# A change to a kernel

A Trainium2 kernel in raw Bass for eight cores. Each change is traced through the code before it is run; then its result is given, and at the end why.

## The inputs

From the reference program:

~~~python
D_MODEL = 1024
BATCH = 8
SEQ = 2048
DEPTH = 4
DEC_BATCH = 128
DEC_SEQ = 8
PAST_LEN = 16384
PAGE_SIZE = 128
POOL_WINDOWS = (2, 4, 8, 16)
N_POOL_GROUPS = len(POOL_WINDOWS)
POOL_GROUP_DIM = D_MODEL // 8
WIDTH_A = N_POOL_GROUPS * POOL_GROUP_DIM
POOL_BUF = max(POOL_WINDOWS) - 1
CHUNK = 128
N_SGU_HEADS = 8
SGU_HEAD_DIM = D_MODEL // N_SGU_HEADS
WIDTH_B = N_SGU_HEADS * SGU_HEAD_DIM
D_FF = 4 * D_MODEL
D_IN = WIDTH_A + 2 * WIDTH_B + 2 * D_MODEL
EPS = 1e-6
kernel_name = "pool_sgu_gated_hybrid_step"
def setup_inputs(seed: int = 0) -> dict:
    key = jax.random.key(seed)
    ks = jax.random.split(key, 24)
    f32 = jnp.float32
    def nrm(k, shape, scale):
        return jax.random.normal(k, shape, f32) * scale
    return {
        "x_prompt": nrm(ks[0], (BATCH, SEQ, D_MODEL), 1.0),
        "x_sample": nrm(ks[1], (DEC_BATCH, DEC_SEQ, D_MODEL), 1.0),
        "state_pool": nrm(ks[2], (DEPTH, DEC_BATCH, POOL_BUF, WIDTH_A), 1.0),
        "w_in": nrm(ks[3], (DEPTH, D_MODEL, D_IN), D_MODEL ** -0.5),
        "w_pool_grp": nrm(ks[4], (DEPTH, N_POOL_GROUPS, POOL_GROUP_DIM, POOL_GROUP_DIM), POOL_GROUP_DIM ** -0.5),
        "pool_scale": 1.0 + nrm(ks[5], (DEPTH, WIDTH_A), 0.1),
        "w_spatial": nrm(ks[6], (DEPTH, N_SGU_HEADS, CHUNK, CHUNK), 0.1),
        "b_spatial": 1.0 + nrm(ks[7], (DEPTH, N_SGU_HEADS, CHUNK), 0.1),
        "ln_v_g": 1.0 + nrm(ks[8], (DEPTH, WIDTH_B), 0.05),
        "ln_v_b": nrm(ks[9], (DEPTH, WIDTH_B), 0.02),
        "w_branch_a": nrm(ks[10], (DEPTH, WIDTH_A, D_MODEL), WIDTH_A ** -0.5),
        "w_branch_b": nrm(ks[11], (DEPTH, WIDTH_B, D_MODEL), WIDTH_B ** -0.5),
        "w_out": nrm(ks[12], (DEPTH, D_MODEL, D_MODEL), D_MODEL ** -0.5),
        "w_up": nrm(ks[13], (DEPTH, D_MODEL, D_FF), D_MODEL ** -0.5),
        "w_down": nrm(ks[14], (DEPTH, D_FF, D_MODEL), D_FF ** -0.5),
        "g_pre_mix": 1.0 + nrm(ks[15], (DEPTH, D_MODEL), 0.05),
        "g_post_mix": 1.0 + nrm(ks[16], (DEPTH, D_MODEL), 0.05),
        "g_pre_ffn": 1.0 + nrm(ks[17], (DEPTH, D_MODEL), 0.05),
        "g_post_ffn": 1.0 + nrm(ks[18], (DEPTH, D_MODEL), 0.05),
    }
~~~

## The kernel

This version passes the check below. Parts that the changes do not touch are left out, as marked.

~~~python
import numpy as np
from contextlib import ExitStack
import concourse.bass as bass
import concourse.mybir as mybir
from concourse.bass_utils import run_bass_kernel_spmd
F32 = mybir.dt.float32
BF16 = mybir.dt.bfloat16
I32 = mybir.dt.int32
AF = mybir.ActivationFunctionType
ALU = mybir.AluOpType
D = 1024
DIN = 4608
DFF = 4096
DEPTH = 4
NCORES = 8
SEQ = 2048
EPS = 1e-6
NTOK = SEQ + 128
TM = 768
B_TOK = [0, 768, 1536]
B_NT = [6, 6, 5]
B_NPR = [768, 768, 512]
C_A, C_U, C_V, C_GA, C_GB = 0, 512, 1536, 2560, 3584
NSLOT = 4
NSG = 5
NX = 3
NH = 5
ROT = 7
B_T, B_AUX = 6, 7
LAG = 12
AW = 896
LD = 16
NPHASE = 6 * DEPTH
LAST = NPHASE - 1
def is_ffn(p):
    return p % 6 >= 3
def blk(p):
    return p % 3
def mixno(p):
    return (p // 6) * 3 + p % 3
def nt(p):
    return B_NT[blk(p)]
def tiles_before(p):
    return (p // 3) * 17 + 6 * (p % 3)
def half_before(m):
    return (m // 3) * 17 + 6 * (m % 3)
def subs(p):
    return [(0, 384), (384, 128 * nt(p) - 384)]
def h_serial(p, i):
    return 17 + tiles_before(p) + i
def h_needed(p, i):
    return tiles_before(p) + i
def v_of(p, idx):
    return divmod(idx, nt(p))
def order(p):
    n = nt(p)
    out = []
    if is_ffn(p):
        out += [("up", i) for i in range(64)]
        for half in range(2):
            by_tile = p == LAST and half == 1
            for ks in range(2 if by_tile else 4):
                out += [("dn", half * n + i, ks) for i in range(n)]
            if by_tile:
                out += [("dn", n + i, ks) for i in range(n) for ks in (2, 3)]
        return out
    first = [("a", i) for i in range(8)]
    second = [("v", i) for i in range(2 * n)]
    out += second + first if p == 0 else first + second
    for k in range(16):
        out.append(("u", k))
        if k >= LAG:
            out.append(("sp", k - LAG))
        if k >= 8 and blk(p) == 0:
            out.append(("mg", k - 8))
    for k in range(18):
        if k < 16:
            out.append(("ga", k))
        if k >= 2:
            out.append(("ba", k - 2))
        if 16 - LAG + k < 16:
            out.append(("sp", 16 - LAG + k))
    for k in range(18):
        if k < 16:
            out.append(("gb", k))
        if k >= 2:
            out.append(("bb", k - 2))
    out += [("out", i) for i in range(2 * n)]
    return out
ORDER = [order(p) for p in range(NPHASE)]
PACE = {"a": 1.3, "v": 1.7, "u": 1.3, "sp": 0.0, "mg": 0.0, "ga": 0.4, "ba": 0.0, "gb": 1.3, "bb": 1.3, "out": 0.0,
        "up": 1.3, "dn": 0.6}
def steps_of(p):
    if p == 0:
        return 27
    n = nt(p - 1)
    if not is_ffn(p - 1):
        return n + 2 + 5 + 2 * (n - 1) + 4
    if p - 1 >= NPHASE - 3:
        return n + 2 + 3 + 2 * (n - 1) + 1
    return n + 2 + 6 + 2 * (n - 1) + 4 + n
def pace(g):
    if g[0] == "u" and g[1] >= LAG - 2:
        return 0.3
    return PACE[g[0]]
def spread(p, count, end=1.0):
    w = [pace(g) for g in ORDER[p]]
    total, acc, at, out = sum(w) * end, 0.0, 0, []
    for x in w:
        acc += x
        upto = min(count, int(count * acc / total + 1e-6))
        out.append(range(at, upto))
        at = upto
    if at < count:
        out[-1] = range(out[-1].start, count)
    return out
STEPS = [spread(p, steps_of(p), 0.9 if is_ffn(p) else 1.0) for p in range(NPHASE)]
def prep_layer(p):
    if p == 0:
        return 0
    return p // 6 + 1 if p % 6 == 5 and p < LAST else None
def prep_at(p):
    n = len(ORDER[p])
    out = [None] * n
    if prep_layer(p) is not None:
        first, pitch = (10, 2) if p == 0 else (16, 7)
        for k in range(10):
            out[first + pitch * k] = k
    return out
PREP = [prep_at(p) for p in range(NPHASE)]
BANK = {}
BEFORE = {}
def plan_banks():
    users = [None] * ROT
    users[B_T] = (0, "T", 16)
    b = 0
    for p in range(NPHASE):
        for g in ORDER[p]:
            if g[0] == "dn" and g[2] > 0:
                continue
            key = (p, g[0], g[1])
            if p == 0 and b == B_T:
                b = 0
            BANK[key] = b
            BEFORE[key] = users[b]
            users[b] = key
            b = (b + 1) % ROT
plan_banks()
def slab_order(p):
    if is_ffn(p):
        return [("up", s) for s in range(8)] + [("dn", s) for s in range(8)]
    a = ["a", "v0", "v1"] if p else ["v0", "v1", "a"]
    return [(x, 0) for x in a + ["u0", "u1", "ga0", "ba", "ga1", "gb0", "bb0", "gb1", "bb1", "out0", "out1"]]
SLABS = []
SLAB = {}
for _p in range(NPHASE):
    for _name in slab_order(_p):
        SLAB[(_p, *_name)] = len(SLABS)
        SLABS.append((_p, *_name))
def build():
    nc = bass.Bass("TRN2", target_bir_lowering=False)
    def din(name, shape):
        return nc.dram_tensor(name, shape, F32, kind="ExternalInput").ap()
    def dout(name, shape):
        return nc.dram_tensor(name, shape, F32, kind="ExternalOutput").ap()
    xp = din("xp", [SEQ, D])
    xs = din("xs", [128, D])
    sp_in = din("sp", [DEPTH, 240, 512])
    w_in = din("w_in", [DEPTH, D, DIN])
    w_pg = din("w_pg", [DEPTH, 4, 128, 128])
    pool_scale = din("pool_scale", [DEPTH, 512])
    w_sp = din("w_sp", [DEPTH, 8, 128, 128])
    b_sp = din("b_sp", [DEPTH, 1024])
    ln_g = din("ln_g", [DEPTH, 1024])
    ln_b = din("ln_b", [DEPTH, 1024])
    w_ba = din("w_ba", [DEPTH, 512, D])
# ... lines 177 to 180 left out
    g_pre_mix, g_post_mix, g_pre_ffn, g_post_ffn = [
        din(n, [DEPTH, D]) for n in ("g_pre_mix", "g_post_mix", "g_pre_ffn", "g_post_ffn")]
    c_ident = din("c_ident", [128, 128])
    c_tril = din("c_tril", [128, 128])
    c_bmask = din("c_bmask", [128, 128])
# ... lines 186 to 192 left out
    w_mg = nc.dram_tensor("w_mg", [DEPTH, 128, 4096], BF16, kind="Internal").ap()
    with ExitStack() as es:
        def sb(name, shape, dt):
            return es.enter_context(nc.sbuf_tensor(name, shape, dt))
        def sem(name):
            return es.enter_context(nc.semaphore(name))
        hT = sb("hT", [128, 8, NTOK], BF16)
        R = sb("R", [128, 32 * TM], BF16)
# ... lines 201 to 225 left out
        ident = sb("ident", [128, 128], F32)
        ident16 = sb("ident16", [128, 128], BF16)
        trilT = sb("trilT", [128, 128], F32)
        bmask = sb("bmask", [128, 128], F32)
# ... lines 230 to 247 left out
        ps = [es.enter_context(nc.psum_tensor(f"ps{i}", [128, 512], F32)) for i in range(8)]
# ... lines 249 to 271 left out
        post_in, pre_in = sem("post_in"), sem("pre_in")
        const_in, id_in, id16_in, rep_in, pst_in = (
            sem("const_in"), sem("id_in"), sem("id16_in"), sem("rep_in"), sem("pst_in"))
        wsp_in, bsb_in, bb_in, wpg_in = sem("wsp_in"), sem("bsb_in"), sem("bb_in"), sem("wpg_in")
        stg_in, lng_in, lnb_in = sem("stg_in"), sem("lng_in"), sem("lnb_in")
# ... lines 277 to 305 left out
        def act_a_count(p, idx):
            m = mixno(p)
            before = 24 * (m // 3) + 8 * (m % 3) + 8 * (m // 3)
            return before + idx + 1 + (2 * max(0, idx - 3) if blk(p) == 2 else 0)
        def slab_freed(k):
            p, name, s = SLABS[k]
            m, n = mixno(p), nt(p)
            if name == "up":
                return pe_done["up"], 64 * m + 8 * s + 8
            v = 2 * half_before(m)
            if name == "dn":
                half, ks = divmod(s, 4)
                return (pe_dnk, 6 * m + 3 * half + ks + 1) if ks < 3 else (pe_done["dn"], v + n * (half + 1))
            return {
                "a": (pe_done["a"], 8 * m + 8),
                "v0": (pe_done["v"], v + n),
                "v1": (pe_done["v"], v + 2 * n),
                "u0": (pe_done["u"], 16 * m + 8),
                "u1": (pe_done["u"], 16 * m + 16),
                "ga0": (pe_done["ga"], 16 * m + 8),
                "ga1": (pe_done["ga"], 16 * m + 16),
                "ba": (pe_done["ba"], 16 * m + 16),
                "gb0": (pe_done["gb"], 16 * m + 8),
                "gb1": (pe_done["gb"], 16 * m + 16),
                "bb0": (pe_done["bb"], 16 * m + 8),
                "bb1": (pe_done["bb"], 16 * m + 16),
                "out0": (pe_done["out"], v + n),
                "out1": (pe_done["out"], v + 2 * n),
            }[name]
        def slab_view(k):
            p, name, _ = SLABS[k]
            t = wslot[k % NSLOT]
            if name == "ba":
                return t[:, :].rearrange("p (k n) -> p k n", k=4)
            return t[:, :].rearrange("p (k n) -> p k n", k=8)
        def slab_source(k):
            p, name, s = SLABS[k]
            l = p // 6
            if name == "up":
                w, c0 = w_up[l], 512 * s
            elif name == "dn":
                w, c0 = w_down[l, 1024 * (s % 4):1024 * (s % 4 + 1), :], 512 * (s // 4)
            elif name == "ba" and blk(p):
                return w_mg[l].rearrange("p (k n) -> p k n", k=4)
            elif name == "ba":
                return w_ba[l].rearrange("(k p) n -> p k n", p=128)
            elif name[:2] == "bb":
                w, c0 = w_bb[l], 512 * int(name[-1])
            elif name[:3] == "out":
                w, c0 = w_out[l], 512 * int(name[-1])
            elif name == "a":
                w, c0 = w_in[l], C_A
            else:
                w, c0 = w_in[l], {"v": C_V, "u": C_U, "ga": C_GA, "gb": C_GB}[name[:-1]] + 512 * int(name[-1])
            return w.rearrange("(k p) n -> p k n", p=128)[:, :, c0:c0 + 512]
        def x_src(tile):
            return xs if tile == 16 else xp[128 * tile:128 * (tile + 1), :]
        def x_dst(tile):
            return ys if tile == 16 else yp[128 * tile:128 * (tile + 1), :]
        def tile_no(p, i):
            return 6 * blk(p) + i
        def lngcol(l, c):
            return pcB[:, l * 8 + c:l * 8 + c + 1]
        def pscol(l, g):
            return pcB[:, 32 + l * 4 + g:32 + l * 4 + g + 1]
        def sample_seqs(g, npr):
            return aext[:, g, LD + npr:LD + npr + 368].rearrange("p (q r) -> p q r", r=23)
        def hT_wait(e, serial):
            if serial < 6:
                e.wait_ge(dve_hT, serial + 1)
            elif serial < 17:
                e.wait_ge(act_hT, serial - 6 + 1)
            else:
                e.wait_ge(hT_in[serial % 17], 16 * (serial // 17))
        def htok_free(e, serial):
            old = serial - NH
            if old >= 17:
                e.wait_ge(hT_in[old % 17], 16 * (old // 17))
            elif old >= 0:
                e.wait_ge(pe_T, old + 1)
        def kind0(p):
            return not is_ffn(p)
        def part(q, s, part_name):
            n = nt(q)
            base = n + 2
            if part_name == "sq":
                return s if s < n else None
            if part_name == "rs":
                return 0 if s == n + 1 else None
            if part_name == "rs2":
                return 0 if not kind0(q) and s == base + 6 + 2 * (n - 1) + 2 else None
            if part_name == "h" and not kind0(q):
                first, pitch = base + 6 + 2 * (n - 1) + 3, 1
            else:
                first, pitch = base + {"p1": 0, "p2": 3, "st": 6, "h": 5}[part_name], 2
            i, off = divmod(s - first, pitch)
            return i if off == 0 and 0 <= i < n else None
        def makes_h(q):
            return q < NPHASE - 3
        def init_part(s, part_name):
            first1, first2 = {"sq": (0, 14), "rs": (7, 20), "h": (8, 21), "t": (9, 22)}[part_name]
            if part_name == "rs":
                return {first1: 0, first2: 1}.get(s)
            if first1 <= s < first1 + 6:
                return 6 + s - first1
            if first2 <= s < first2 + 5:
                return 12 + s - first2
            return None
        def tensor_program(pe):
            n_aux = [0]
            n_auxw = [0]
            def transpose_h(serial):
                q = serial % NH
                pv = ps[B_T][:, :].bitcast(BF16).rearrange("p (c t) -> p c t", c=8)
                if serial > 0:
                    hT_wait(pe, serial - 1)
                pe.wait_ge(dve_h, serial + 1)
                if serial == 0:
                    pe.wait_ge(id16_in, 16)
                last = None
                for c in range(8):
                    last = pe.transpose(out=pv[:, c, :], in_=htok[q][:, c * 128:(c + 1) * 128], identity=ident16[:])
                last.then_inc(pe_T, 1)
            def aux_free():
                if n_aux[0]:
                    pe.wait_ge(dve_aux, n_aux[0])
                n_aux[0] += 1
            def prep(l, k):
                if k == 9:
                    aux_free()
                    pe.wait_ge(wpg_in, 16 * (l + 1))
                    pv = ps[B_AUX][:, 0:256].bitcast(BF16)
                    for gg in range(4):
                        last = pe.transpose(out=pv[:, gg * 128:(gg + 1) * 128], in_=wpg[:, gg, :], identity=ident16[:])
                    last.then_inc(pe_aux, 1)
                    return
                if k == 0:
                    if l == 0:
                        aux_free()
                        pe.wait_ge(pst_in, 32)
                        pe.wait_ge(id_in, 16)
                        pe.transpose(out=ps[B_AUX][:, 0:48], in_=stage[2][0:48, 0:128],
                                     identity=ident[0:48, 0:48]).then_inc(pe_aux, 1)
                    return
                h0 = 4 * ((k - 1) % 2)
                aux_free()
                last = None
                if k <= 2:
                    pe.wait_ge(wsp_in, 16 * (l + 1))
                    for hh in range(4):
                        last = pe.transpose(out=ps[B_AUX][:, hh * 128:(hh + 1) * 128],
                                            in_=stage[0][:, (h0 + hh) * 128:(h0 + hh + 1) * 128], identity=ident[:])
                elif k <= 4:
                    if l == 0:
# ... lines 460 to 472 left out
            def sample_state(l, hh):
                aux_free()
                pe.wait_ge(stg_in, 32 * (l + 1))
                stg = stage[2][:, :].rearrange("p (a f) -> p a f", a=2)
                last = None
                for g in range(4):
                    last = pe.transpose(out=ps[B_AUX][:, g * 128:g * 128 + 120], in_=stg[0:120, hh, g * 128:(g + 1) * 128],
                                        identity=ident[0:120, 0:120])
                last.then_inc(pe_aux, 1)
            def a_outputs(p, which):
# ... lines 483 to 494 left out
                last.then_inc(pe_aux, 1)
            for p in range(NPHASE):
                l, m, n, t0 = p // 6, mixno(p), nt(p), B_TOK[blk(p)]
                sub = subs(p)
# ... lines 499 to 501 left out
                def need_h(i):
                    while hT_seen[0] < i:
                        hT_seen[0] += 1
                        hT_wait(pe, h_needed(p, hT_seen[0]))
                slab_seen = set()
                def slab(name, s=0):
                    k = SLAB[(p, name, s)]
                    if k not in slab_seen:
                        pe.wait_ge(slab_in[k % NSLOT], 16 * (k // NSLOT + 1))
                        slab_seen.add(k)
                    return slab_view(k)
                for pos, g in enumerate(ORDER[p]):
                    kind, idx = g[0], g[1]
                    if kind != "dn" or g[2] == 0:
                        key = (p, kind, idx)
                        bank = ps[BANK[key]]
                        if BEFORE[key] is not None:
                            free_sem, free_val = bank_read(BEFORE[key])
                            pe.wait_ge(free_sem, free_val)
# ... lines 521 to 529 left out
                    elif kind == "v":
                        half, i = v_of(p, idx)
                        if p == 0 and idx == 0:
                            for first in range(4):
                                transpose_h(first)
                        if p == 0 and half == 0 and 0 < i < 3:
                            transpose_h(i + 3)
# ... lines 537 to 620 left out
                    else:
# ... lines 622 to 632 left out
                        elif i == n - 1:
                            last.then_inc(pe_dnk, 1)
                    if samp and not is_ffn(p):
                        if g == ("a", 1) or g == ("a", 3):
                            sample_state(l, idx // 2)
                        if g == ("v", 1) or g == ("v", 5):
                            a_outputs(p, idx // 4)
                    for s in STEPS[p][pos]:
                        if p == 0:
                            serial = init_part(s, "t")
                            if serial is not None:
                                transpose_h(serial)
                    if PREP[p][pos] is not None:
                        prep(prep_layer(p), PREP[p][pos])
        def prep_aux_count(l):
            return 10 + 13 * l
        def scalar_program(act):
            def square0(i, serial_wait=None):
                c = act_c["sq0"]
                if c:
                    act.wait_ge(act_sq0, c)
                act.activation(out=sqj[:, :], in_=oT[:, i, :], func=AF.Square,
                               accum_out=ssq[:, i:i + 1]).then_inc(act_sq0, 1)
                act_c["sq0"] += 1
            act_c = {"sq0": 0}
            def copy_h(serial):
                pv = ps[B_T][:, :].bitcast(BF16).rearrange("p (c t) -> p c t", c=8)
                tile = serial % 17
                act.wait_ge(pe_T, serial + 1)
                act.activation(out=hT[:, :, tile * 128:(tile + 1) * 128], in_=pv, func=AF.Copy).then_inc(act_hT, 1)
            def boundary(q, s):
                tb = tiles_before(q)
                i = part(q, s, "sq")
                if i is not None:
                    if tb + i:
                        act.wait_ge(act_sq, tb + i)
                    if tb and i == 0:
                        act.wait_ge(act_st, min(tb, tiles_before(NPHASE - 3)))
                    if i == 0:
                        act.wait_ge(*bank_read((q, "dn" if is_ffn(q) else "out", 2 * nt(q) - 1)))
                    if q == 0 and i == 0:
                        act.wait_ge(act_sq0, 17)
                    act.activation(out=sqj[:, :], in_=oT[:, i, :], func=AF.Square,
                                   accum_out=ssq[:, i:i + 1]).then_inc(act_sq, 1)
                if not makes_h(q):
                    return
                i = part(q, s, "st")
                if i is not None:
                    act.wait_ge(dve_p2, tb + i + 1)
                    if i:
# ... lines 683 to 685 left out
                    tile = tile_no(q, i)
                    dst = ms[:, tile:tile + 1] if kind0(q) else ssq[:, i:i + 1]
                    act.activation(out=sqj[:, :], in_=oT[:, i, :], func=AF.Square, accum_out=dst).then_inc(act_st, 1)
            def out_free(p, i):
                if p == 0:
                    act.wait_ge(dve_h, 12 + i + 1 if i < 5 else 12)
                    return
                q = p - 1
                if i < nt(q):
                    act.wait_ge(x_out[i], 16 * stores(q, i))
                    if makes_h(q):
                        act.wait_ge(dve_h, h_serial(q, i) + 1)
                        act.wait_ge(act_st, tiles_before(q) + i + 1)
                else:
                    act.wait_ge(x_out[i], 16 * stores(q - 1, i))
            for p in range(NPHASE):
# ... lines 702 to 716 left out
                for pos, g in enumerate(ORDER[p]):
# ... lines 718 to 720 left out
                    if kind == "a":
# ... lines 722 to 736 left out
                        if samp and n0 + N > npr:
# ... lines 738 to 744 left out
                            act.activation(out=stage[1][:, j * 128:(j + 1) * 128], in_=bank[:, o0:o0 + 128],
                                           func=AF.Copy).then_inc(act_a, 1)
                        if idx == 7 and not samp:
                            act.wait_ge(act_a, act_a_count(p, 7))
                            act.wait_ge(act_head, m + 1)
# ... lines 750 to 781 left out
                    elif kind in ("ga", "gb"):
                        N = sub[idx % 2][1]
# ... lines 784 to 805 left out
                    elif kind == "dn" and g[2] == 3:
# ... lines 807 to 812 left out
                        if p == LAST:
# ... lines 814 to 820 left out
                            if half == 1:
# ... lines 822 to 824 left out
                                act.activation(out=rr[:, i:i + 1], in_=rrl[:, i:i + 1], func=AF.Exp,
                                               scale=-0.5).then_inc(act_fr, 1)
                    for s in STEPS[p][pos]:
                        if p == 0:
                            serial = init_part(s, "sq")
                            if serial is not None:
                                i = serial % 6
                                act.wait_ge(x0_in[i], 32 if serial < 12 else 48)
                                square0(i)
                            serial = init_part(s, "t")
                            if serial is not None:
                                copy_h(serial)
                        else:
                            boundary(p - 1, s)
        def stores(q, i):
            return sum(1 for p in range(q + 1) if i < nt(p))
        def vector_program(v):
            own = [0]
            def mark(inst):
                inst.then_inc(dve_own, 1)
                own[0] += 1
                return own[0]
            n_aux = [0]
            def aux_ready():
                n_aux[0] += 1
                v.wait_ge(pe_aux, n_aux[0])
# ... lines 851 to 868 left out
            def newton_free():
                v.wait_ge(dve_own, own[0])
                if rs_n[0]:
                    v.wait_ge(dve_rs, rs_n[0])
            def rsqrt_plain(n):
                newton_free()
                mark(v.tensor_scalar(out=nra[:, 0:n], in0=ssq[:, 0:n], scalar1=1.0 / 1024.0, scalar2=EPS,
                                     op0=ALU.mult, op1=ALU.add))
                newton(n, rr[:, 0:n], dve_rs)
                rs_n[0] += 1
            def eps_term(q):
                n, t0 = nt(q), 6 * blk(q)
                v.wait_ge(act_st, tiles_before(q - 3) + n)
                v.wait_ge(dve_own, own[0])
                k = mark(v.tensor_scalar(out=epsq[:, 0:n], in0=ms[:, t0:t0 + n], scalar1=1.0 / 1024.0, scalar2=EPS,
                                         op0=ALU.mult, op1=ALU.add))
                v.wait_ge(dve_own, k)
                mark(v.scalar_tensor_tensor(out=epsq[:, 0:n], in0=epsq[:, 0:n], scalar=EPS, in1=epsq[:, 0:n],
                                            op0=ALU.mult, op1=ALU.mult))
            def rsqrt_eps(n):
                newton_free()
                mark(v.scalar_tensor_tensor(out=nra[:, 0:n], in0=ssq[:, 0:n], scalar=1.0 / 1024.0, in1=epsq[:, 0:n],
                                            op0=ALU.mult, op1=ALU.add))
                newton(n, rr[:, 0:n], dve_rs)
                rs_n[0] += 1
            def h_of_input(serial, i):
                htok_free(v, serial)
                v.scalar_tensor_tensor(out=htok[serial % NH][:, :], in0=oT[:, i, :], scalar=rr[:, i:i + 1], in1=g_pre[:],
                                       op0=ALU.mult, op1=ALU.mult).then_inc(dve_h, 1)
            def boundary(q, s):
                tb, n = tiles_before(q), nt(q)
                if part(q, s, "rs") is not None:
                    if kind0(q):
                        v.wait_ge(act_sq, tb + n)
                        rsqrt_plain(n)
                    else:
                        eps_term(q)
                        v.wait_ge(act_sq, tb + n)
                        rsqrt_eps(n)
                i = part(q, s, "p1")
                if i is not None:
                    if i == 0:
                        v.wait_ge(dve_rs, rs_n[0])
                        v.wait_ge(post_in, 16 * (q // 3 + 1))
                    v.scalar_tensor_tensor(out=oT[:, i, :], in0=oT[:, i, :], scalar=rr[:, i:i + 1], in1=g_post[:],
                                           op0=ALU.mult, op1=ALU.mult).then_inc(dve_p1, 1)
                i = part(q, s, "p2")
                if i is not None:
                    v.wait_ge(dve_p1, tb + i + 1)
                    v.wait_ge(x_in[(tb + i) % NX], 16 * ((tb + i) // NX + 1))
                    v.tensor_tensor(out=oT[:, i, :], in0=oT[:, i, :], in1=xin[(tb + i) % NX][:], op=ALU.add).then_inc(dve_p2, 1)
                if not makes_h(q):
                    return
                if part(q, s, "rs2") is not None:
                    v.wait_ge(act_st, tb + n)
                    rsqrt_plain(n)
                i = part(q, s, "h")
                if i is not None:
                    serial = h_serial(q, i)
                    htok_free(v, serial)
                    if i == 0:
                        v.wait_ge(pre_in, 16 * (q // 3 + 2))
                        if not kind0(q):
                            v.wait_ge(dve_rs, rs_n[0])
                    if kind0(q):
                        v.wait_ge(dve_p2, tb + i + 1)
                        v.tensor_tensor(out=htok[serial % NH][:, :], in0=oT[:, i, :], in1=g_pre[:], op=ALU.mult).then_inc(dve_h, 1)
# ... lines 936 to 973 left out
            def sample_state(hh):
                aux_ready()
                for g in range(4):
                    dst = sample_seqs(g, 512)[:, hh * 8:(hh + 1) * 8, 0:15]
                    inst = v.tensor_copy(out=dst, in_=ps[B_AUX][:, g * 128:g * 128 + 120].rearrange("p (q r) -> p q r", r=15))
                inst.then_inc(dve_aux, 1)
            def a_outputs(which):
                aux_ready()
                if which == 0:
                    v.tensor_copy(out=stage[2][0:15, 0:512], in_=ps[B_AUX][0:15, :]).then_inc(dve_aux, 1)
                else:
                    v.tensor_copy(out=stage[1][:, 512:1024], in_=ps[B_AUX][:, :]).then_inc(dve_aux, 1)
# ... lines 986 to 989 left out
                def E(off, length):
                    if kind == "p":
                        return aext[:, g, LD + c0 + off:LD + c0 + off + length]
                    return sample_seqs(g, npr)[:, :, 15 + off:15 + off + length]
                def Tm(t, off, length):
                    if kind == "p":
                        return t[:, 15 + off:15 + off + length]
                    return t[:, 0:368].rearrange("p (q r) -> p q r", r=23)[:, :, 15 + off:15 + off + length]
# ... lines 998 to 1023 left out
            def pooling(p):
# ... lines 1025 to 1029 left out
                for seg in segs:
# ... lines 1031 to 1037 left out
                    for gA, gB in ((3, 2), (1, 0)):
                        if own[0]:
                            v.wait_ge(dve_own, own[0])
                        A = pool_chain(p, gA, seg, tmpA[0], tmpA[1], t3A)
                        B = pool_chain(p, gB, seg, tmpB[0], tmpB[1], t3B)
                        a = b = True
                        while a or b:
                            if a:
                                a = next(A, "end") != "end"
                                if a:
                                    yield
                            if b:
                                b = next(B, "end") != "end"
                                if b:
                                    yield
            def v_finish(p):
                l, m, n = p // 6, mixno(p), nt(p)
                samp = blk(p) == 2
                v.wait_ge(dve_vst, 2 * half_before(m) + 2 * n)
                for i in range(n):
                    mark(v.bn_aggr(out=vmv[:, i, :], in_=vstats[:, i, :, :].rearrange("p a s -> p (a s)")))
                newton_free()
                mark(v.tensor_scalar(out=nra[:, 0:n], in0=vmv[:, 0:n, 1], scalar1=EPS, scalar2=None, op0=ALU.add))
                newton(n, vrs[:, 0:n], dve_rs)
                rs_n[0] += 1
                v.wait_ge(dve_rs, rs_n[0])
                v.scalar_tensor_tensor(out=vnm[:, 0:n], in0=vmv[:, 0:n, 0], scalar=-1.0, in1=vrs[:, 0:n], op0=ALU.mult,
                                       op1=ALU.mult).then_inc(dve_vnm, 1)
                v.wait_ge(dve_vnm, m + 1)
                for i in range(n - samp):
                    v.tensor_scalar(out=B3[:, i, :], in0=B3[:, i, :], scalar1=vrs[:, i:i + 1], scalar2=vnm[:, i:i + 1],
                                    op0=ALU.mult, op1=ALU.add).then_inc(dve_vn, 1)
            v.wait_ge(pre_in, 16)
            for i in range(6):
                v.wait_ge(act_rr0, i + 1)
                h_of_input(i, i)
                copy_h0(v, i)
            for p in range(NPHASE):
                l, m, n = p // 6, mixno(p), nt(p)
                sub = subs(p)
                npr = B_NPR[blk(p)]
                samp = blk(p) == 2
                vb = 2 * half_before(m)
                pool = None if is_ffn(p) else pooling(p)
                pool_left = [pool is not None]
                def pool_ops(k):
                    for _ in range(k):
                        if pool_left[0] and next(pool, "end") == "end":
                            pool_left[0] = False
                            v.memset(t3B[:, 15:16], 0.0).then_inc(dve_dT, 1)
                for pos, g in enumerate(ORDER[p]):
                    kind, idx = g[0], g[1]
                    if kind != "dn":
                        bank = ps[BANK[(p, kind, idx)]]
                    if kind == "v":
                        half, i = v_of(p, idx)
                        v.wait_ge(act_v, vb + idx + 1)
                        src = stage[0] if samp and i == n - 1 else B3[:, i, :]
                        v.bn_stats(out=vstats[:, i, half, :], in_=src[:, half * 512:(half + 1) * 512]).then_inc(dve_vst, 1)
                        if p:
                            pool_ops(3)
                        if idx == 2 * n - 1:
                            if p:
                                pool_ops(100)
                            v_finish(p)
                    elif kind == "u":
                        if p == 0:
                            pool_ops(3)
                    elif kind == "gb":
                        if samp and idx == 4:
                            v.wait_ge(act_vs, 2 * (l + 1))
                            v.wait_ge(lng_in, 16 * (l + 1))
                            k = mark(v.tensor_tensor(out=stage[0][:, :], in0=stage[0][:, :], in1=stage[1][:], op=ALU.mult))
                            v.wait_ge(dve_own, k)
                            v.wait_ge(lnb_in, 16 * (l + 1))
                            v.tensor_tensor(out=stage[0][:, :], in0=stage[0][:, :], in1=stage[2][:], op=ALU.add).then_inc(
                                dve_svs, 1)
                    elif kind == "sp":
                        h, nn = divmod(idx, 2)
                        n0, N = sub[nn]
                        npt = N // 128 - (samp and nn == 1)
                        v.wait_ge(pe_done["sp"], 16 * m + idx + 1)
                        if idx == 0:
                            v.wait_ge(dve_aux, prep_aux_count(l))
                        pv = bank[:, 0:npt * 128].rearrange("p (a t) -> p a t", a=npt)
                        k = mark(v.scalar_tensor_tensor(out=pv, in0=pv, scalar=lngcol(l, h),
                                                        in1=Cm[:, h, :].unsqueeze(1).broadcast_to([128, npt, 128]),
                                                        op0=ALU.mult, op1=ALU.add))
                        if npt * 128 < N:
                            pv = bank[:, npt * 128:N]
                            k = mark(v.scalar_tensor_tensor(out=pv, in0=pv, scalar=lngcol(l, h), in1=Cs[:, h, :],
                                                            op0=ALU.mult, op1=ALU.add))
                        v.wait_ge(dve_own, k)
                        v.wait_ge(act_u, 16 * m + idx + 1)
                        v.tensor_tensor(out=B0[:, h, n0:n0 + N], in0=B0[:, h, n0:n0 + N], in1=bank[:, 0:N],
                                        op=ALU.mult).then_inc(dve_sp, 1)
                    elif kind == "ba":
                        j, nn = divmod(idx, 2)
                        n0, N = sub[nn]
                        v.wait_ge(pe_done["ba"], 16 * m + idx + 1)
                        v.wait_ge(act_ga, 16 * m + idx + 1)
                        v.tensor_tensor(out=B2[:, j, n0:n0 + N], in0=bank[:, 0:N], in1=sgring[(32 * m + idx) % NSG][:, 0:N],
                                        op=ALU.mult).then_inc(dve_ba, 1)
                    elif kind == "bb":
                        j, nn = divmod(idx, 2)
                        n0, N = sub[nn]
                        v.wait_ge(pe_done["bb"], 16 * m + idx + 1)
                        v.wait_ge(act_gb, 16 * m + idx + 1)
                        k = mark(v.tensor_tensor(out=bank[:, 0:N], in0=bank[:, 0:N],
                                                 in1=sgring[(32 * m + 16 + idx) % NSG][:, 0:N], op=ALU.mult))
                        v.wait_ge(dve_own, k)
                        v.tensor_tensor(out=B2[:, j, n0:n0 + N], in0=B2[:, j, n0:n0 + N], in1=bank[:, 0:N],
                                        op=ALU.add).then_inc(dve_bb, 1)
                    elif kind == "up":
                        j, nn = divmod(idx, 2)
                        n0, N = sub[nn]
                        v.wait_ge(act_up, 64 * m + idx + 1)
                        v.tensor_tensor(out=fT[:, j, n0:n0 + N], in0=fT[:, j, n0:n0 + N], in1=fT[:, j, n0:n0 + N],
                                        op=ALU.mult).then_inc(dve_sq, 1)
                    elif kind == "dn" and p == LAST and idx >= n and g[2] == 3:
                        finish(v, idx - n)
                    if samp and not is_ffn(p):
                        if g == ("a", 1) or g == ("a", 3):
                            sample_state(idx // 2)
                        if g == ("v", 1) or g == ("v", 5):
                            a_outputs(idx // 4)
                    for s in STEPS[p][pos]:
                        if p == 0:
                            b = init_part(s, "rs")
                            if b is not None:
                                v.wait_ge(act_sq0, 12 if b == 0 else 17)
                                v.wait_ge(act_rr0, 6)
                                rsqrt_plain(6 - b)
                            serial = init_part(s, "h")
                            if serial is not None:
                                if serial in (6, 12):
                                    v.wait_ge(dve_rs, rs_n[0])
                                h_of_input(serial, serial % 6)
                        else:
                            boundary(p - 1, s)
                    if PREP[p][pos] is not None:
                        prep(prep_layer(p), PREP[p][pos])
                    if p == LAST and g == ("up", 63):
                        eps_term(p)
        def copy_h0(v, serial):
            pv = ps[B_T][:, :].bitcast(BF16).rearrange("p (c t) -> p c t", c=8)
            v.wait_ge(pe_T, serial + 1)
            v.tensor_copy(out=hT[:, :, serial * 128:(serial + 1) * 128], in_=pv).then_inc(dve_hT, 1)
        def last_x(i):
            return xin[i] if i < NX else stage[i - NX]
        def finish(v, i):
            n = nt(LAST)
            v.wait_ge(act_fq, n + i + 1)
            v.tensor_tensor(out=nry[:, i:i + 1], in0=ssq[:, i:i + 1], in1=ssq2[:, i:i + 1], op=ALU.add).then_inc(dve_fsum, 1)
            v.wait_ge(dve_fsum, i + 1)
            v.scalar_tensor_tensor(out=nra[:, i:i + 1], in0=nry[:, i:i + 1], scalar=1.0 / 1024.0, in1=epsq[:, i:i + 1],
                                   op0=ALU.mult, op1=ALU.add).then_inc(dve_fs, 1)
            finish_tile(v, i)
        def finish_tile(v, i):
            tb = tiles_before(LAST)
            v.wait_ge(act_fr, i + 1)
            if i == 0:
                v.wait_ge(post_in, 16 * (LAST // 3 + 1))
            v.scalar_tensor_tensor(out=oT[:, i, :], in0=oT[:, i, :], scalar=rr[:, i:i + 1], in1=g_post[:], op0=ALU.mult,
                                   op1=ALU.mult).then_inc(dve_p1, 1)
            v.wait_ge(dve_p1, tb + i + 1)
            v.wait_ge(xl_in[i], 16)
            v.tensor_tensor(out=oT[:, i, :], in0=oT[:, i, :], in1=last_x(i)[:], op=ALU.add).then_inc(dve_p2, 1)
        dve_fsum = sem("dve_fsum")
        def gpsimd_program(pool):
            for k, (p, name, s) in enumerate(SLABS):
                if k >= NSLOT:
                    free_sem, free_val = slab_freed(k - NSLOT)
                    pool.wait_ge(free_sem, free_val)
                    if SLABS[k - NSLOT][1] == "ba" and blk(SLABS[k - NSLOT][0]) == 0:
                        pool.wait_ge(mg_out, 16 * (p // 6 + 1))
                if name == "ba" and blk(p) == 1:
                    pool.wait_ge(mg_out, 16 * (p // 6 + 1))
                pool.dma_start(out=slab_view(k), in_=slab_source(k)).then_inc(slab_in[k % NSLOT], 16)
                if name == "gb0" and blk(p) == 0:
                    pool.wait_ge(act_mg, 8 * (p // 6) + 8)
                    pool.dma_start(out=w_mg[p // 6], in_=wslot[SLAB[(p, "ba", 0)] % NSLOT][:, :]).then_inc(mg_out, 16)
                if p == 0 and k == 0:
                    pool.dma_start(out=ident16[:], in_=c_ident).then_inc(id16_in, 16)
                    pool.wait_ge(x0_in[3], 16)
                if p == 0 and k == 2:
                    pool.dma_start(out=rep16[:], in_=c_rep).then_inc(rep_in, 16)
                if (p == 0 and k == 3) or (prep_layer(p) and (name, s) == ("up", 0)):
                    l = prep_layer(p)
                    if l:
                        pool.wait_ge(pe_aux, prep_aux_count(l - 1) + 4)
                        pool.wait_ge(pe_done["mg"], 8 * l)
                    pool.dma_start(out=bb16[:], in_=ln_b[l:l + 1, :].broadcast_to([128, 1024])).then_inc(bb_in, 16)
                    pool.dma_start(out=wpg[:], in_=w_pg[l].rearrange("g c d -> c g d")).then_inc(wpg_in, 16)
        def sync_program(sp):
            def load_x(q, i):
                tb = tiles_before(q) + i
                if tb >= NX:
                    sp.wait_ge(dve_p2, tb - NX + 1)
                tile = tile_no(q, i)
                if q >= 3:
                    sp.wait_ge(x_out[i], 16 * stores(q - 3, i))
                sp.dma_start(out=xin[tb % NX][:], in_=(x_src if q < 3 else x_dst)(tile)).then_inc(x_in[tb % NX], 16)
            def store_x(q, i):
                sp.wait_ge(dve_p2, tiles_before(q) + i + 1)
                sp.dma_start(out=x_dst(tile_no(q, i)), in_=oT[:, i, :]).then_inc(x_out[i], 16)
            def transpose_h(q, i):
                serial = h_serial(q, i)
                tile = tile_no(q, i)
                sp.wait_ge(dve_h, serial + 1)
                sp.dma_start_transpose(out=hT[:, :, tile * 128:(tile + 1) * 128], in_=htok[serial % NH][:, :]).then_inc(
                    hT_in[tile], 16)
            def rows(half):
                l, ffn = divmod(half, 2)
                if half:
                    sp.wait_ge(dve_p1, 17 * half)
                sp.dma_start(out=g_post[:], in_=(g_post_ffn if ffn else g_post_mix)[l:l + 1, :].broadcast_to(
                    [128, 1024])).then_inc(post_in, 16)
                if half < 7:
                    sp.wait_ge(dve_h, 17 + 17 * half)
                    src = g_pre_mix[l + 1:l + 2, :] if ffn else g_pre_ffn[l:l + 1, :]
                    sp.dma_start(out=g_pre[:], in_=src.broadcast_to([128, 1024])).then_inc(pre_in, 16)
            def prep_loads(l):
                if l:
                    sp.wait_ge(svs_out, 16 * l)
                    sp.wait_ge(sps_out, 256 * l)
                    sp.wait_ge(dve_svs, l)
                sp.dma_start(out=stage[0][:].rearrange("p (h s) -> p h s", h=8),
                             in_=w_sp[l].rearrange("h t s -> t h s")).then_inc(wsp_in, 16)
                sp.dma_start(out=stage[1][:], in_=b_sp[l:l + 1, :].broadcast_to([128, 1024])).then_inc(bsb_in, 16)
            def sample_loads(l):
                if l:
                    sp.wait_ge(dve_svs, l)
                else:
                    sp.wait_ge(dve_aux, 1)
                stg = stage[2][:, :].rearrange("p (a f) -> p a f", a=2)
                for hh in range(2):
                    sp.dma_start(out=stg[0:120, hh, :], in_=sp_in[l, hh * 120:(hh + 1) * 120, :]).then_inc(stg_in, 16)
                sp.dma_start(out=sps[l, :, 0:7, :],
                             in_=sp_in[l].rearrange("(q r) f -> q r f", r=15)[:, 8:15, :]).then_inc(old_out, 16)
            def sample_stores(l):
                base = prep_aux_count(l)
                sp.wait_ge(dve_aux, base + 3)
                sp.dma_start(out=spp[l], in_=stage[2][0:15, 0:512]).then_inc(spp_out, 16)
                sp.wait_ge(dve_aux, base + 4)
                for q in range(16):
                    sp.dma_start(out=sps[l, q, 7:15, :], in_=stage[1][q * 8:(q + 1) * 8, 512:1024]).then_inc(sps_out, 16)
                sp.wait_ge(sps_out, 256 * (l + 1))
                sp.dma_start(out=stage[1][:], in_=ln_g[l:l + 1, :].broadcast_to([128, 1024])).then_inc(lng_in, 16)
                sp.wait_ge(spp_out, 16 * (l + 1))
                sp.dma_start(out=stage[2][:], in_=ln_b[l:l + 1, :].broadcast_to([128, 1024])).then_inc(lnb_in, 16)
            sp.dma_start(out=oT[:, 0, :], in_=x_src(0)).then_inc(x0_in[0], 16)
            sp.dma_start(out=g_pre[:], in_=g_pre_mix[0:1, :].broadcast_to([128, 1024])).then_inc(pre_in, 16)
            for i in range(1, 6):
                if i == 4:
                    sp.wait_ge(slab_in[0], 16)
                sp.dma_start(out=oT[:, i, :], in_=x_src(i)).then_inc(x0_in[i], 16)
            sp.dma_start(out=ident[:], in_=c_ident).then_inc(id_in, 16)
            sp.dma_start(out=trilT[:], in_=c_tril).then_inc(const_in, 16)
            sp.dma_start(out=bmask[:], in_=c_bmask).then_inc(const_in, 16)
# ... lines 1298 to 1305 left out
            for i in range(NX):
                load_x(0, i)
            for p in range(1, NPHASE):
                q, l = p - 1, p // 6
                if p % 6 == 1:
# ... lines 1311 to 1316 left out
                for i in range(n):
# ... lines 1318 to 1323 left out
                    elif q + 1 < LAST:
                        load_x(q + 1, i + NX - n)
                    if makes_h(q) and not is_ffn(q) and i:
                        transpose_h(q, i - 1)
                if makes_h(q):
                    for i in range(n) if is_ffn(q) else (n - 1,):
                        transpose_h(q, i)
                if q % 3 == 2:
# ... lines 1332 to 1355 left out
_CONSTS = None
def _consts():
    global _CONSTS
    if _CONSTS is None:
# ... lines 1360 to 1370 left out
        _CONSTS = dict(c_ident=ident, c_tril=tril, c_bmask=bmask, c_rep=rep, c_invcnt=invcnt)
    return _CONSTS
_NC = None
def kernel(x_prompt, x_sample, state_pool, w_in, w_pool_grp, pool_scale, w_spatial, b_spatial,
# ... lines 1375 to 1378 left out
    if _NC is None:
        _NC = build()
# ... lines 1381 to 1404 left out
~~~

## The check

Each version is built for the chip and then run in the instruction-level simulator with its race detector on. The run must end, and the outputs must be finite and agree with the reference within bounds. A version can fail by a data race, a semaphore race, a deadlock, NaN or inf, wrong values, a read of memory that it has not written, or a refusal by the build. The simulator fills memory that was never written with NaN and refuses most reads of bytes that still belong to an earlier tile.

## Change 1, to the kernel above

~~~diff
--- before.py
+++ after.py
@@ -98,7 +98,7 @@
         return n + 2 + 5 + 2 * (n - 1) + 4
     if p - 1 >= NPHASE - 3:
         return n + 2 + 3 + 2 * (n - 1) + 1
-    return n + 2 + 6 + 2 * (n - 1) + 4 + n
+    return n + 2 + 8 + 2 * (n - 1) + 3 + n
 def pace(g):
     if g[0] == "u" and g[1] >= LAG - 2:
         return 0.3
@@ -393,11 +393,11 @@
             if part_name == "rs":
                 return 0 if s == n + 1 else None
             if part_name == "rs2":
-                return 0 if not kind0(q) and s == base + 6 + 2 * (n - 1) + 2 else None
+                return 0 if not kind0(q) and s == base + 8 + 2 * (n - 1) + 2 else None
             if part_name == "h" and not kind0(q):
-                first, pitch = base + 6 + 2 * (n - 1) + 3, 1
+                first, pitch = base + 8 + 2 * (n - 1) + 3, 1
             else:
-                first, pitch = base + {"p1": 0, "p2": 3, "st": 6, "h": 5}[part_name], 2
+                first, pitch = base + {"p1": 0, "p2": 3, "st": 8, "h": 5}[part_name], 2
             i, off = divmod(s - first, pitch)
             return i if off == 0 and 0 <= i < n else None
         def makes_h(q):
@@ -1095,14 +1095,11 @@
                         src = stage[0] if samp and i == n - 1 else B3[:, i, :]
                         v.bn_stats(out=vstats[:, i, half, :], in_=src[:, half * 512:(half + 1) * 512]).then_inc(dve_vst, 1)
                         if p:
-                            pool_ops(3)
+                            pool_ops(2)
                         if idx == 2 * n - 1:
-                            if p:
-                                pool_ops(100)
                             v_finish(p)
                     elif kind == "u":
-                        if p == 0:
-                            pool_ops(3)
+                        pool_ops(100 if idx == 15 else 2 if p else 3)
                     elif kind == "gb":
                         if samp and idx == 4:
                             v.wait_ge(act_vs, 2 * (l + 1))
@@ -1205,6 +1202,7 @@
             v.tensor_tensor(out=oT[:, i, :], in0=oT[:, i, :], in1=last_x(i)[:], op=ALU.add).then_inc(dve_p2, 1)
         dve_fsum = sem("dve_fsum")
         def gpsimd_program(pool):
+            pool.dma_start(out=ident16[:], in_=c_ident).then_inc(id16_in, 16)
             for k, (p, name, s) in enumerate(SLABS):
                 if k >= NSLOT:
                     free_sem, free_val = slab_freed(k - NSLOT)
@@ -1218,7 +1216,6 @@
                     pool.wait_ge(act_mg, 8 * (p // 6) + 8)
                     pool.dma_start(out=w_mg[p // 6], in_=wslot[SLAB[(p, "ba", 0)] % NSLOT][:, :]).then_inc(mg_out, 16)
                 if p == 0 and k == 0:
-                    pool.dma_start(out=ident16[:], in_=c_ident).then_inc(id16_in, 16)
                     pool.wait_ge(x0_in[3], 16)
                 if p == 0 and k == 2:
                     pool.dma_start(out=rep16[:], in_=c_rep).then_inc(rep_in, 16)
~~~

### Trace

1. The hunks in order.
 - `steps_of`: the count for phases after a feed-forward phase becomes `n + 2 + 8 + 2 * (n - 1) + 3 + n`. The mix formula `n + 2 + 5 + 2 * (n - 1) + 4` is untouched.
 - `part`: "st" starts at `base + 8` instead of `base + 6`, for both kinds of phase. "rs2" and the feed-forward "h" move by 2. This touches `act_st`, `ms`, `ssq`, `rr`, `htok`.
 - Vector program: pooling takes 2 steps per "v" group, no longer drains before `v_finish`, and continues in the "u" groups, with a drain at `u` 15. This touches `tmpA`, `tmpB`, `t3A`, `t3B`, `dve_dT`.
 - GpSimd program: the `ident16` load moves ahead of slab 0; `id16_in` is unchanged.

2. Do the step counts still hold every part? For feed-forward q with n = 6, base = 8, the last "h" is s = 8+8+10+3+5 = 34 and the count is 6+2+8+10+3+6 = 35. For mix q with n = 6 the last "st" is 8+8+10 = 26 and the count is 6+2+5+10+4 = 27. With n = 5 the last "st" is 7+8+8 = 23 and the count is 24. Every part is executed, but the last mix "st" now occupies the very last step.

3. Where in the phase do those steps fall? `spread` places a step after the group at which `count * acc / total` passes it. In mix phases `end` is 1.0 and "out" has pace 0.0, so `acc` reaches `total` at the last "bb". All 27 steps of p = 1 and p = 2 come before the first "out". There `out_free`, with its wait on `act_st`, finds every "st" already issued.

4. In feed-forward phases `end` is 0.9, so steps reach into the "dn" groups. Take p = 3: n = 6, 64 "up" at 1.3 = 83.2, 48 "dn" at 0.6 = 28.8, sum 112, times 0.9 = 100.8. The previous phase is q = 2, a mix phase with nt = 5, so 24 steps. "dn" of half 0 with ks = 3 sits at dn positions 18 + i, because each ks pass has 6 groups.

5. Question: does ACT reach `out_free(3, i)` before its own "st" for tile i? `out_free` has, for `i < nt(q)` and `makes_h(q)`: `act.wait_ge(act_st, tiles_before(q) + i + 1)`. `act_st` is incremented only by ACT's activation in `boundary`, at step `base + 8 + 2i` = 15 + 2i for n = 5. A group's steps run after the group's own code on ACT.
 - i = 0: 18 dn groups done, acc 94.0, 24*94.0/100.8 = 22.38, so steps 0..21 issued; "st" 0 is step 15, issued.
 - i = 3: acc 95.8, 22.81, steps 0..21; "st" 3 is step 21, issued.
 - i = 4: acc 96.4, 22.95, steps 0..21; "st" 4 is step 23, not issued.
 Step 22 comes after dn 22 (97.0 gives 23.09). Step 23 needs acc of 100.8, that is 29.33 dn groups, so it lies after dn position 29.

6. Was this closed before the change? With "st" at `base + 6` tile 4 was step 7+6+8 = 21, inside 0..21. The old schedule fits with nothing to spare, and the move by 2 puts it past the wait.

7. Can another engine supply the missing count? At i = 4 the wait asks for `tiles_before(2) + 5` = 12 + 5 = 17. "st" of q = 0 gives 6, q = 1 gives 6, q = 2 gives 4 by then: 16. The 17th is later in ACT's own stream, so ACT waits on itself. No DVE or PE progress changes this value.

8. Is the call really at half 0? The body at `elif kind == "dn" and g[2] == 3:` is left out. Half 0 fills the first columns of `oT[:, i, :]`, and `out_free` is ACT's printed guard for that tile: it holds the waits on the `x_out` store, on `dve_h` and on the reading "st". A guard placed only at half 1 would leave the half-0 write unordered against the store and DVE's read. The call at dn position 22 is therefore an inference, and a strong one.

9. The same question for p = 4, q = 3 (feed-forward, 35 steps): "st" i is step 16 + 2i, last 26, and 32 steps are issued by dn 18, so `act_st` is fine. "h" 4 is step 33 while 33 steps (0..32) precede dn 22, so ACT waits there on `dve_h`. DVE makes no ordinary "dn" wait, and its "rs2" needs only `act_st` from ACT step 26. It reaches "h" alone, so this wait ends.

10. `eps_term(q)` waits for `tiles_before(q - 3) + n`; those "st" are a whole phase or more older. "rs2" at base+8+2(n-1)+2 follows the last "st" by two steps on the same spread, so no cycle arises there.

11. The `ident16` load: the destination and increment are unchanged, and PE still has `pe.wait_ge(id16_in, 16)` at serial 0. The load depends on nothing earlier, so this hunk closes.

12. Pooling: the generator is drained at `u` 15, ahead of every "ba" in `ORDER`, and `v_finish` uses `vmv`, `nra`, `vrs`, `vnm`. Both streams stay on DVE, and `newton_free` waits for all of `dve_own`. The bodies of `pooling` and `pool_chain` and the scratch placement are partly left out, so an overlap with regions written during "u" cannot be excluded or shown. The first "dn" of p = 3 comes after three pooled phases.

13. Ranking: the pooling move shows no fault in the printed lines. The ACT self-wait at p = 3, tile 4 follows from the schedule arithmetic and is independent of timing. The forecast is that ACT stops for ever at `act_st >= 17`, `oT` tile 4 is never filled, and the remaining engines stall behind it.

Verdict before the run: it deadlocks (chance of passing: 6 in 100).

### Result

The version deadlocked.

~~~text
DeadlockException: Deadlock detected!
simulate(): machine quiescent with 5 timeline(s) still parked — deadlock:
  Core 0: ACT waits for an instruction of its own.
  Core 0: ACT is stuck at I-25599 (EventSemaphore, just before kernel.py:811): act_st (Sem151) is 16 and must be >= 17. ACT I-25606 (Activation, kernel.py:688) would add 1, but comes 7 instructions after this wait, on the same engine; 102 more instructions would add to it.
  Core 0: PL is stuck at I-37978 (EventSemaphore, just before kernel.py:1214): pe_dnk (Sem114) is 3 and must be >= 4. PE I-4229 (Matmult, kernel.py:629) would add 1, but comes 8 instructions after I-4221, where PE is stuck; 68 more instructions would add to it.
  Core 0: PE is stuck at I-4221 (EventSemaphore, just before kernel.py:629): act_dn (Sem123) is 4 and must be >= 5. ACT I-25600 (Activation, kernel.py:811) would add 1, but comes 1 instruction after I-25599, where ACT is stuck; 131 more instructions would add to it.
  Core 0: DVE is stuck at I-31565 (EventSemaphore, just before kernel.py:1152): act_up (Sem122) is 64 and must be >= 65. ACT I-25620 (Activation, kernel.py:805) would add 1, but comes 21 instructions after I-25599, where ACT is stuck; 703 more instructions would add to it.
  Core 0: SP is stuck at I-38788 (EventSemaphore, just before kernel.py:1240): dve_p2 (Sem166) is 17 and must be >= 18. DVE I-31656 (TensorTensor, kernel.py:919) would add 1, but comes 91 instructions after I-31565, where DVE is stuck; 118 more instructions would add to it.
~~~

## Trying a fix

Step 5 found this: `act_st` is 16 and must be >= 17 because ACT reaches `out_free(3, 4)` before "st" 4, step 23. The mix half of `"st": 8` set it off. Mix phases need offset 6, step 21; feed-forward phases can keep 8.

~~~diff
--- before.py
+++ after.py
@@ -398,5 +398,5 @@
                 first, pitch = base + 8 + 2 * (n - 1) + 3, 1
             else:
-                first, pitch = base + {"p1": 0, "p2": 3, "st": 8, "h": 5}[part_name], 2
+                first, pitch = base + {"p1": 0, "p2": 3, "st": 6 if kind0(q) else 8, "h": 5}[part_name], 2
             i, off = divmod(s - first, pitch)
             return i if off == 0 and 0 <= i < n else None
~~~

For p = 3, "st" 4 returns to step 21 and steps 0..21 precede the wait, so the count of 17 is reached; p = 9, 15 and 21 repeat this arithmetic. Feed-forward q has its last "st" at step 26 of 35, ahead of the guarded writes. The patch adds no step. The remaining risk is the longer pooling span, whose scratch placement is not printed, although p = 0 already pooled during "u". Chance of passing: 82 in 100.

The patched version passed the check.

The run confirms the order for p = 3 and the pooling move in the simulator; the patched version was not run on a chip. The patch cures the self-wait and gives up the later "st" for mix phases. "Mix phases need offset 6" is too wide: q = 0 and 1 precede mix phases, whose steps all come before the first "out" (step 3), and for q = 2 an `end` of 0.86 would issue step 23 ahead of the wait by the same arithmetic. "Step 26 of 35" fits n = 6; with n = 5 it is step 23 of 31.

## Why change 1 failed

An engine cannot pass a wait that only its own later instruction satisfies. The rule follows from the code and the message. Before the change, "st" 4 at step 21 was the last step issued ahead of that wait, which protected these lines without a spare step. The Trainium skill's page on hangs names unsatisfiable semaphore waits as a cause, so a chip would hang too (not run).

The trace in hindsight. Steps 5 to 7 decided it and hold. Step 9 is loose in one clause: DVE does not reach "h" alone, since `htok_free` and the `pre_in` wait make it depend on SP's transfers; this did not decide the result.

Step 8 rested on the left-out ACT "dn" body and called the half-0 call an inference. The message supports it: `act_dn` stands at 4 and `pe_dnk` at 3, so four half-0 tiles were copied and the fifth is held.

Step 12 left the pooling move open because `pooling` and `pool_chain` are partly left out. The patched version keeps that move and passes, which settles it for the simulator. The same pass shows no harm there from the moved `ident16` load of step 11. Neither hunk was run alone.

To carry over. When a change delays a step in a schedule spread over groups, recompute for each phase which group issues that step on its engine, and compare it with every earlier wait on the same engine that needs the step's increment.
